# A change to a kernel

A Trainium2 kernel in raw Bass. Each change is traced through the code before it is run; then its result is given, and at the end why.

## The inputs

From the reference program:

~~~python
D_MODEL = 2048
BATCH = 1
SEQ = 256
DEPTH = 2
CHUNK = 64
N_MIXERS = 2
N_GDN_LAYERS = (DEPTH + 1) // 2
N_S5_LAYERS = DEPTH // 2
GDN_K_HEADS = 16
GDN_V_HEADS = 32
GDN_HEAD_K = 128
GDN_HEAD_V = 128
GDN_CONV = 4
GDN_KEY_DIM = GDN_K_HEADS * GDN_HEAD_K
GDN_VAL_DIM = GDN_V_HEADS * GDN_HEAD_V
GDN_CONV_DIM = 2 * GDN_KEY_DIM + GDN_VAL_DIM
GDN_PROJ_DIM = GDN_CONV_DIM + GDN_VAL_DIM + 2 * GDN_V_HEADS
S5_GROUP_CH = 16
S5_GROUPS = D_MODEL // S5_GROUP_CH
S5_STATE = 64
FF_DIM = 4 * D_MODEL
PLE_DIM = 256
NORM_EPS = 1e-6
L2_EPS = 1e-6
kernel_name = 'hybrid_gdn_s5_stream_encoder'
~~~

The reference program's inputs, by name, type and shape:

~~~text
x: float32 [1, 256, 2048]
p: float32 [2, 1, 256, 256]
norm_mix: float32 [2, 2048]
norm_mlp: float32 [2, 2048]
norm_ple: float32 [2, 2048]
norm_final: float32 [2048]
gdn_w_in: float32 [1, 2048, 12352]
gdn_conv_w: float32 [1, 4, 8192]
gdn_a_log: float32 [1, 32]
gdn_dt_bias: float32 [1, 32]
gdn_o_norm: float32 [1, 128]
gdn_w_out: float32 [1, 4096, 2048]
s5_w_in: float32 [1, 2048, 2048]
s5_lam_re: float32 [1, 128, 64]
s5_lam_im: float32 [1, 128, 64]
s5_log_step: float32 [1, 128]
s5_b_re: float32 [1, 128, 64, 16]
s5_b_im: float32 [1, 128, 64, 16]
s5_c_re: float32 [1, 128, 16, 64]
s5_c_im: float32 [1, 128, 16, 64]
s5_d: float32 [1, 2048]
s5_w_out: float32 [1, 2048, 4096]
mlp_w_up: float32 [2, 2048, 8192]
mlp_w_down: float32 [2, 8192, 2048]
ple_w_proj: float32 [2, 256, 2048]
ple_w_gate: float32 [2, 2048, 2048]
~~~

## The kernel

This version passes the check below. Parts that the changes do not touch are left out, as marked.

~~~python
import math
from contextlib import ExitStack
import concourse.bass as bass
from concourse import mybir
ALU = mybir.AluOpType
ACT = mybir.ActivationFunctionType
F32 = mybir.dt.float32
F32R = mybir.dt.float32r
def span(x, n):
    return slice(x, x + n) if isinstance(x, int) else bass.ds(x, n)
P = 128
NT = 256
D = 2048
KT = D // P
# ... lines 15 to 26 left out
UNITS = 32
# ... lines 28 to 39 left out
def trunk(nc, t, out):
    with ExitStack() as ctx:
        S = Sems(nc, ctx)
        def sb(name, shape, dt=F32, scope=ctx):
            return scope.enter_context(nc.sbuf_tensor(name, shape, dt))
        bank = [ctx.enter_context(nc.psum_tensor(f"bank{i}", [P, 512], F32)) for i in range(8)]
        acc = bank[0:2]
        A, B, C, Dk, E, F = bank[2:8]
# ... lines 48 to 84 left out
        ident, ones = consts[:, 0:128], consts[:, 128:256]
# ... lines 86 to 135 left out
        c_in = sb("c_in", [P, 2, 64], F32, g5)
        same_ch = sb("same_ch", [P, 64], F32, g5)
        sb("wp_stays", [P, 2, 2, P], F32, g5)
        b_pow = sb("b_pow", [P, 2, 2, 4, 32], F32, g5)
        c_pow = sb("c_pow", [P, 2, 2, 160], F32, g5)
        b_out = sb("b_out", [P, 512], F32, g5)
        r_out = sb("r_out", [P, 2, 2, 64], F32, g5)
        k_out = sb("k_out", [P, 224], F32, g5)
        powers = sb("powers", [P, 2, 4, 64], F32, g5)
        c_blk = sb("c_blk", [P, 2, 2, 64], F32, g5)
        d_blk = sb("d_blk", [P, 32], F32, g5)
        now = d_in[:, 8:32].rearrange("p (k a) -> p k a", a=2)
        g5.close()
        g6 = ExitStack()
        st = sb("st", [P, 4, 2, 64], F32, g6)
        x = sb("x", [P, 2, 2, 4, 64], F32, g6)
        x_sin = sb("x_sin", [P, 4, 2, 64], F32, g6)
        z5 = sb("z5", [P, 2, NT], F32, g6)
        uf = sb("uf", [P, 4, 4, 64], F32, g6)
        g6.close()
        gl = normed
        row_out = [raw[2 + g // 4][:, (g % 4) * 512:(g % 4 + 1) * 512] for g in range(8)]
        g2.close()
        h_dram = nc.dram_tensor("h_scratch", (P, KT, NT), F32, kind="Internal").ap()
        gc_dram = nc.dram_tensor("gc_scratch", (2, KH, 2 * P), F32, kind="Internal").ap()
        b_dram = nc.dram_tensor("b_scratch", (UNITS, P, 512), F32, kind="Internal").ap()
# ... lines 162 to 168 stand in the diff
        w_up_d = [t["mlp_w_up"][l].rearrange("(kt p) n -> p kt n", p=P) for l in range(2)]
        w_down_d = [t["mlp_w_down"][l].rearrange(split4, p=P, c=4) for l in range(2)]
        w_gate_d = [t["ple_w_gate"][l].rearrange("(kt p) n -> p kt n", p=P) for l in range(2)]
        w_pp_d = [t["ple_w_proj"][l].rearrange("(kt p) n -> p kt n", p=P) for l in range(2)]
        w_s5i_d = t["s5_w_in"][0].rearrange("(kt p) n -> p kt n", p=P)
        w_s5o_d = t["s5_w_out"][0].rearrange("(kt p) n -> p kt n", p=P)
        plan, n0, t0 = {}, GDN_CHUNKS, GDN_CHUNKS
        shapes = [("gout", 8, 4, 2)]
        for l in range(2):
            if l == 1:
                shapes += [("s5in", 4, 4, 4), ("s5out", 8, 4, 4)]
            for hf in range(2):
                shapes += [(f"up{l}{hf}", 8, 4, 4), (f"down{l}{hf}", 8, 4, 2)]
            shapes += [(f"ple{l}", 4, 4, 4)]
        for name, rounds, chunks, tiles in shapes:
            plan[name] = (n0, t0, rounds, chunks, tiles)
            n0 += rounds * chunks
            t0 += rounds * tiles
        N_CHUNKS = n0
        def landed_before(n):
            if n < GDN_CHUNKS:
                return n // 3 + 1
            m = n - GDN_CHUNKS
            return m // 4 + 1 + (GDN_CHUNKS // 3 if m % 4 < 3 else 0)
        def raw_slot(n):
            return n % 3 if n < GDN_CHUNKS else (n - GDN_CHUNKS) % 4
# ... lines 195 to 197 left out
        def load(sp, slot, src, split_done):
            if split_done is not None:
                sp.wait_ge(S("lo_ready"), split_done)
            sp.dma_start(raw[slot][:, :].rearrange("p (k n) -> p k n", k=KT), src).then_inc(S(f"raw_landed{slot}"), 16)
# ... lines 202 to 253 left out
        def norm_sum(eng, k):
            eng.wait_ge(S("sq_summed"), KT * (k + 1) + 1)
            eng.matmul(F[:, 0:NT], ones, sqb[:, 0, :], start=True, stop=True).then_inc(S("sq_summed"), 1)
        def norm_root(eng, k):
            eng.wait_ge(S("sq_summed"), 2 + KT * (k + 1))
            eng.activation(rms[:, :], F[:, 0:NT], ACT.Sqrt, scale=1.0 / D, bias=eps[:, 0:1]).then_inc(S("rms_root"), 1)
# ... lines 260 to 263 left out
        def s5_rounds(eng, tile):
            for j in range(4):
                tile(0, j)
            with eng.Fori(1, 3) as i:
                for j in range(4):
                    tile(i, j)
            for j in range(4):
                tile(3, j)
        def ahead(i, j, d):
            return not isinstance(i, int) or 0 <= 4 * i + j + d < KT
# ... lines 274 to 294 left out
        def one_of(d, v):
            return d[v] if isinstance(v, int) else d[bass.ds(v, 1)][0]
        def s5_weights(eng, m):
            n0 = plan["s5in"][0]
            if m < KT:
                src = w_s5i_d[:, :, m * P:(m + 1) * P]
            else:
                j = m - KT
                src = w_s5o_d[:, :, (j % 2) * D + (j // 2) * P:(j % 2) * D + (j // 2 + 1) * P]
            load(eng, m % 4, src, 4 * (n0 + m) - 12)
        block = ctx.enter_context(nc.Block())
        @block.sync
        def _(sp):
# ... lines 308 to 320 left out
                    step = 256 if c in (0, 3, 4, 5) else P
                    if c == 3:
                        sp.wait_ge(S("dec_ready"), r + 1)
                        sp.dma_start(gcr[:, :, :].rearrange("p (b h) q -> p b (h q)", b=2),
                                     gc_rows(r + 1)).then_inc(S("gcr_in"), 16)
                    load(sp, (4 + c) % 3, w_in_d[:, :, span(r * step + base, P)], 24 * r + 4 * (c + 2))
            for c in range(2):
                n = GDN_CHUNKS - 2 + c
                col = 8192 + 256 * (KH - 1) + P * c
                load(sp, n % 3, w_in_d[:, :, col:col + P], 4 * (n - 2))
            def gout_src(i, j):
                return w_gout_d[j % 2][:, :, span(i * 256 + (j // 2) * P, P)] if not isinstance(i, int) else \
                    w_gout_d[j % 2][:, :, (2 * i + j // 2) * P:(2 * i + j // 2 + 1) * P]
            for j in range(4):
                n = GDN_CHUNKS + j
                if j == 3:
                    sp.wait_ge(S("mid_lo"), 1 + KH)
                    sp.wait_ge(S("h_saved"), 16)
                    sp.dma_start(h[:, :, :], h_dram).then_inc(S("h_loaded"), 16)
                load(sp, j, gout_src(0, j), 4 * (n - 2))
            def s5_parameters(v):
                if not isinstance(v, int) or v:
                    sp.wait_ge(S("spread"), v)
                for ri, nm in enumerate(("re", "im")):
                    sp.dma_start(b_in[:, ri, :, :], one_of(t[f"s5_b_{nm}"][0].rearrange(
                        "(c r g) p e -> c (g p) r e", g=2, r=2), v)).then_inc(S("bc_in"), 16)
                    sp.dma_start(c_in[0:64, ri, :], one_of(t[f"s5_c_{nm}"][0].rearrange(
# ... lines 348 to 368 stand in the diff
                if name == "gout":
                    src = gout_src(i, j)
                elif name[:2] == "up":
                    src = w_up_d[int(name[2])][:, :, col(512, int(name[3]) * 4096 + j * P)]
                elif name[:4] == "down":
                    src = w_down_d[int(name[4])][2 * int(name[5]) + j % 2][:, :, col(256, (j // 2) * P)]
                elif name[:3] == "ple":
                    l = int(name[3])
                    src = w_gate_d[l][:, :, col(512, j * P)]
                elif name == "s5in":
                    src = w_s5i_d[:, :, col(512, j * P)]
                else:
                    src = w_s5o_d[:, :, col(256, (j % 2) * D + (j // 2) * P)]
                load(sp, j, src, i * 16 + (4 * (n0 + j) - (12 if name != "gout" else 8)))
                if name[:3] == "ple":
                    if l or not isinstance(i, int) or j >= 2:
                        sp.wait_ge(S("projected"), i * 4 + (16 * l + j - 1))
                    sp.dma_start(wp[:, j % 2, :, :], w_pp_d[l][:, :, col(512, j * P)]).then_inc(S(f"wp_in{j % 2}"), 16)
                if name in unit_of and j == 2:
                    s5_parameters(i + unit_of[name])
            for name, (n0, t0, rounds, chunks, tiles) in plan.items():
                first = 0
                if name == "ple0":
                    first = 1
                    for j in range(4):
                        sub_loads(name, 0, j)
                        if j == 1:
                            sp.wait_ge(S("C_ready"), UNITS)
                            sp.dma_start(pn[:, :, :], t["p"][0][0].rearrange("(b p) e -> p b e", p=P)).then_inc(S("p_in"), 16)
                if name == "s5in":
                    for j in range(4):
                        sub_loads(name, 0, j)
                    sp.wait_ge(S("b_saved"), 32 * UNITS)
                    sp.wait_ge(S("c_saved"), 16 * UNITS)
# ... lines 403 to 412 stand in the diff
                with sp.Fori(first, rounds) as i:
                    for j in range(4):
                        sub_loads(name, i, j)
                if name == "s5out":
                    sp.wait_ge(S("s5_lo"), 1 + KT)
                    sp.dma_start(pn[:, :, :], t["p"][1][0].rearrange("(b p) e -> p b e", p=P)).then_inc(S("p_in"), 16)
            for i in range(8):
                sp.wait_ge(S("row_ready"), i + 1)
                sp.dma_start(out[0].rearrange("(b p) d -> b p d", p=P)[i % 2][:, (i // 2) * 512:(i // 2 + 1) * 512],
                             row_out[i]).then_inc(S(f"stored{i % 2}"), 16)
            for a in range(2):
                sp.wait_ge(S(f"stored{a}"), 64)
        @block.tensor
        def _(pe):
            for name in ("sq_summed", "sq_summed"):
                pe.sem_inc(S(name), 1)
            def turn_x(src, again):
                for g in range(8):
                    bk = (C, Dk, E, F)[g % 4]
                    if g >= 4:
                        pe.wait_ge(*((S("h0_ready"), g - 3) if again else (S("act_ready0"), 2 * (g - 4) + 2)))
                    for a in range(2):
                        for b in range(2):
                            mm = pe.transpose(bk[:, a * NT + b * P:a * NT + (b + 1) * P],
                                              src[:, b, (2 * g + a) * P:(2 * g + a + 1) * P], ident)
                    mm.then_inc(S("x_turned"), 1)
            pe.wait_ge(S("lam_in"), 16 * LAM_PARAMS)
            pe.transpose(F[:, 0:P], rows[:, 3, :], ident)
            pe.wait_ge(S("steps_ready"), 1)
            pe.transpose(F[:, P:P + 64], rows[0:64, 4, :], ident[0:64, 0:64]).then_inc(S("vectors_turned"), 1)
            pe.wait_ge(S("params_in"), 16 * N_PARAMS)
            pe.transpose(A[:, 0:P], rows[:, 0, :], ident).then_inc(S("vectors_turned"), 1)
# ... lines 445 to 447 left out
            for i in (1, 2):
                mm = pe.transpose(A[:, i * P:(i + 1) * P], rows[:, i, :], ident)
# ... lines 450 to 467 left out
            def key_products(r):
                pe.wait_ge(S("qkn_ready"), r + 1)
                for b in range(2):
                    mm = pe.matmul(F[:, b * P:(b + 1) * P], kq[:, 1, b, :], kq[:, 1, b, :], start=True, stop=True)
                mm.then_inc(S("kk_done"), 1)
            kq = qkn[:, :, :].rearrange("p (a b) q -> p a b q", a=2)
            for n in range(4):
                for q in range(QUARTERS):
# ... lines 476 to 478 left out
                    if n == 2 and q == 1:
                        pe.wait_ge(S("setup_vectors"), 8)
                        pe.transpose(F[0:64, 0:P], ga[:, 0, :], ident).then_inc(S("gc_turned"), 1)
# ... lines 482 to 493 left out
            def four(bk, lhs, rhs, name, turn_=False):
                for m in range(4):
                    if turn_:
                        mm = pe.transpose(bk[:, m * P:(m + 1) * P], lhs[:, m, :], ident)
# ... lines 498 to 501 left out
            def core(r, s):
# ... lines 503 to 506 left out
                elif s == 1:
                    w("power_out", 4, 1)
                    four(C, PT, Pm, "power_done")
                    four(F, Pm, PT, "power_done")
                elif s == 2:
# ... lines 512 to 516 left out
                    four(F, P2, P2T, "power_done")
# ... lines 518 to 527 left out
                elif s == 4:
# ... lines 529 to 532 left out
                    for b in range(2):
                        mm = pe.transpose(E[:, b * P:(b + 1) * P], kq[:, 1, b, :], ident)
# ... lines 535 to 544 left out
                elif s == 7:
# ... lines 546 to 548 left out
                    four(F, L2, RT, "X_done")
# ... lines 550 to 553 left out
                elif s == 9:
                    w("RT_ready", 7, 6)
                    four(A, RT, None, "D_turned", True)
                    for m in range(4):
                        mm = pe.matmul(F[:, 64 * m:64 * m + 64], Mp[64:128, m, :], RT[64:128, m, 64:128],
# ... lines 559 to 562 left out
                    for b in range(2):
                        for hd in range(2):
                            mm = pe.transpose(Dk[:, (2 * b + hd) * P:(2 * b + hd + 1) * P], y[:, 2 + hd, b * P:(b + 1) * P], ident)
# ... lines 566 to 572 left out
                elif s == 11:
# ... lines 574 to 579 left out
                    for hd in range(2):
                        mm = pe.matmul(F[:, hd * P:(hd + 1) * P], Kbe[:, hd, :], RT[:, 2 + hd, :], start=True, stop=True)
# ... lines 582 to 608 left out
                elif s == 16:
                    w("osq_ready")
                    pe.matmul(E[:, :], ones, osq[:, :, :].rearrange("p m q -> p (m q)"), start=True, stop=True).then_inc(S("osum_done"), 1)
# ... lines 612 to 625 left out
            def turn_p(l):
                pe.wait_ge(S("p_in"), 16 * (l + 1))
                for e in range(2):
                    for b in range(2):
                        mm = pe.transpose(E[:, e * NT + b * P:e * NT + (b + 1) * P], pn[:, b, e * P:(e + 1) * P], ident)
                mm.then_inc(S("p_turned"), 1)
            def turn_c(v):
                pe.wait_ge(S("c_spread"), v + 1)
                if not isinstance(v, int) or v:
                    pe.wait_ge(S("c_copied"), v)
                for e in range(2):
                    mm = pe.transpose(A[:, e * P:(e + 1) * P], c_blk[:, e, :, :].rearrange("p g q -> p (g q)"), ident)
                mm.then_inc(S("c_turned"), 1)
            def turn_b_and_kernel(v):
                pe.wait_ge(S("B_ready"), v + 1)
                if not isinstance(v, int) or v:
                    pe.wait_ge(S("b_copied"), v)
                for a in range(2):
                    for ri in range(2):
                        mm = pe.transpose(C[:, (2 * a + ri) * P:(2 * a + ri + 1) * P],
                                          b_pow[:, a, ri, :, :].rearrange("p t q -> p (t q)"), ident)
                mm.then_inc(S("b_turned"), 1)
                pe.wait_ge(S("C_ready"), v + 1)
                if not isinstance(v, int) or v:
                    pe.wait_ge(S("k_copied"), v)
                for a in range(2):
                    for ri in range(2):
                        mm = pe.matmul(Dk[32 * a:32 * a + 32, 0:P], b_pow[:, a, ri, 0, :], c_pow[:, a, ri, 0:P],
# ... lines 654 to 660 stand in the diff
                for a in range(4):
                    for ri in range(2):
                        mm = pe.matmul((A, B)[j % 2][:, (2 * a + ri) * 64:(2 * a + ri + 1) * 64], m_b[:, j % 2, a, ri, :],
                                       uf[:, j, a, :], start=True, stop=True)
                mm.then_inc(S("v_done"), 1)
            def outputs(ct, i, j):
                pe.wait_ge(S(f"c_in{j % 2}"), i * 160 + 80 * (j // 2 + 1))
                pe.wait_ge(S("x_ready"), ct + 1)
                if not isinstance(ct, int) or ct >= 2:
                    pe.wait_ge(S("z_ready"), ct - 1)
                for a in range(4):
                    dst = (C, Dk)[j % 2][:, a * 64:(a + 1) * 64]
                    later = (C, Dk)[j % 2][:, a * 64 + 1:(a + 1) * 64]
                    pe.matmul(dst, m_t[:, j % 2, a, :], uf[:, j, a, :], start=True, stop=False)
# ... lines 675 to 680 stand in the diff
                    pe.wait_ge(S("s5_lo"), ct)
                for t_ in range(4):
                    for a in range(4):
                        mm = pe.matmul((E, F)[j % 2][32 * a:32 * a + 32, t_ * 64:(t_ + 1) * 64], ident[:, 32 * t_:32 * t_ + 32],
                                       z5[:, j % 2, a * 64:(a + 1) * 64], start=True, stop=True)
                mm.then_inc(S("z_turned"), 1)
            def back_one(i, j):
                return (i, j - 1) if j else (i - 1, 3)
            def s5_out_early(c, q):
                n0, t0 = plan["s5out"][0:2]
                pe.wait_ge(S("s5_lo"), 1 + QK * (q + 1))
                multiply(pe, n0 + c, q, c, c, mid, tile_free=t0 + c - 1 if q == 0 else None)
            def s5_in_tile(i, j):
                n0, t0 = plan["s5in"][0:2]
                ct = i * 4 + j
                state_inputs(ct, i, j)
                for q in range(QUARTERS):
                    if ahead(i, j, 3):
                        multiply(pe, ct + (n0 + 3), q, (j + 1) % 2, (j + 1) % 2, act, tile_free=ct + (t0 + 2) if q == 0 else None)
                    elif q < 2:
                        s5_out_early(*((0, 0), (0, 1), (1, 0), (1, 1), (0, 2), (1, 2))[2 * (j - 1) + q])
                    if q == 0 and ahead(i, j, -1):
# ... lines 703 to 708 stand in the diff
                        turn_p(1)
                        pe.wait_ge(S("pT_ready"), 2)
                if name == "s5in":
                    for q in range(QUARTERS):
                        pe.wait_ge(S("act_ready"), 1 + KT * norm_of[name] + QK * (q + 1))
                        multiply(pe, n0, q, 0, 0, act, tile_free=t0 - 1 if q == 0 else None)
                        if q == 1:
                            norm_sum(pe, norm_of[name])
# ... lines 717 to 722 stand in the diff
                        by_channel(ct, ct)
                    for c in range(2):
                        s5_out_early(c, 3)
                    continue
                def product_round(i):
                    for j in range(2 if name == "s5out" and isinstance(i, int) else 0, 4):
                        n = i * 4 + (n0 + j)
                        two = tiles == 2
                        tj = j // 2 if two else j
                        tau = i * tiles + (t0 + tj)
                        for q in range(QUARTERS):
                            if name in norm_of and j == 0 and isinstance(i, int):
                                pe.wait_ge(S("act_ready"), 1 + KT * norm_of[name] + QK * (q + 1))
                            if name == "gout" and j == 0 and q == 0:
                                pe.wait_ge(S("mid_lo"), 1 + KH)
                            if name[:4] == "down" and j == 0 and q == 0:
                                pe.wait_ge(S("hidden_lo"), 1 + 32 * (2 * int(name[4]) + int(name[5]) + 1))
                            multiply(pe, n, q, j % 2, tj % 2, act if tiles == 4 and name != "s5out" else mid,
                                     k0=KT * (j % 2) if two else 0, kend=2 * KT if two else KT,
                                     tile_free=tau - 1 if q == 0 and (not two or j % 2 == 0) else None)
                            if q == 1 and name in norm_of and j == 0 and isinstance(i, int):
                                norm_sum(pe, norm_of[name])
                        if name in unit_of and j == 0:
                            turn_c(i + unit_of[name])
                        if name in unit_of and j == 3:
                            turn_b_and_kernel(i + unit_of[name])
                        if name == "ple0" and j == 0 and isinstance(i, int):
                            turn_p(0)
                            pe.wait_ge(S("pT_ready"), 1)
                            pe.wait_ge(S("b_copied"), UNITS)
                            pe.wait_ge(S("k_copied"), UNITS)
# ... lines 754 to 768 left out
            for g in range(8):
# ... lines 770 to 773 left out
                for a in range(4):
                    mm = pe.transpose((A, B)[g % 2][:, a * P:(a + 1) * P], h[:, 4 * c4 + a, b * P:(b + 1) * P], ident)
                mm.then_inc(S("row_turned"), 1)
        @block.scalar
        def _(se):
# ... lines 779 to 786 left out
            def A_(dst, src, f=ACT.Copy, **kw):
                return se.activation(dst, src, f, **kw)
# ... lines 789 to 797 left out
            for dst, src, name in params:
                se.dma_start(dst, src, allow_slow_non_contiguous=dst.shape[-1] == 1).then_inc(S(name), 16)
            se.wait_ge(S("vectors_turned"), 1)
            link(A_(cf[:, 0:2, :].rearrange("p a b -> p (a b)"), F[:, 0:P]))
            A_(cf[:, 2, :], F[:, P:P + 64], ACT.Exp).then_inc(S("vectors_ready"), 1)
# ... lines 803 to 815 left out
            for kt in range(KT):
                se.wait_ge(S("x_turned"), kt // 2 + 1)
                A_(act[:, kt, 0:NT], (C, Dk, E, F)[kt // 2 % 4][:, (kt % 2) * NT:(kt % 2 + 1) * NT],
# ... lines 819 to 844 left out
            for g in range(8):
                se.wait_ge(S("x_turned"), 8 + g + 1)
                se.wait_ge(S("x_squared"), 2)
                A_(h0[:, 2 * g:2 * g + 2, :].rearrange("p k n -> p (k n)"), (C, Dk, E, F)[g % 4][:, :]).then_inc(S("h0_ready"), 1)
# ... lines 849 to 852 left out
            def gate_tanh(n, par, src, ready, v_ready, first=False):
# ... lines 854 to 856 left out
                A_(tanh[:, par, :], src, ACT.Tanh, scale=0.5).then_inc(S("tanh_ready"), 1)
# ... lines 858 to 870 left out
            def o_lengths(r):
                se.wait_ge(S("osum_done"), r + 1)
                A_(fl(orn), E[:, :], ACT.Ln, scale=1.0 / (128 * 128), bias=eps[:, 0:1]).then_inc(S("o_log"), 1)
# ... lines 874 to 891 left out
            for n in range(3):
                half_copy(se, n + 1, n, n % 2, first=n < 2)
                if n == 0:
                    se.wait_ge(S("gc_turned"), 1)
                    A_(gcT[0:64, :], F[0:64, 0:P]).then_inc(S("gc_turned_out"), 1)
# ... lines 897 to 906 left out
            def core(r, s):
# ... lines 908 to 923 left out
                elif s == 4:
                    w("kv_turned", 2, 1)
                    for hd in range(2):
                        mm = A_(Kbe[:, hd, :], E[:, P:2 * P], scale=col(H_BEXP + hd))
                    mm.then_inc(S("sides_ready"), 1)
                    for hd in range(2):
                        mm = A_(kd[:, hd, :], E[:, 0:P], scale=col(H_KD + hd))
# ... lines 931 to 936 left out
                elif s == 7:
# ... lines 938 to 940 left out
                    A_(fl(WT), F[:, :]).then_inc(S("WT_ready"), 1)
                elif s == 9:
# ... lines 943 to 946 left out
                    A_(corners(WT), F[0:64, 0:256]).then_inc(S("WT_ready"), 1)
# ... lines 948 to 954 left out
                elif s == 11:
                    w("chunk_done", 5, 2)
                    A_(fl(nW)[:, 0:256], F[:, 0:256], scale=-1.0).then_inc(S("sides_ready"), 1)
# ... lines 958 to 999 left out
            def head(r, last):
                for s in range(24):
                    ahead = {17: (17, 18, 19), 18: (), 19: ()}
                    for s_ in ahead.get(s, (s,)):
# ... lines 1004 to 1054 left out
            def unit_out(v):
                se.wait_ge(S("b_turned"), v + 1)
                if not isinstance(v, int) or v:
                    se.wait_ge(S("b_saved"), v * 32)
                A_(b_out[:, :], C[:, :]).then_inc(S("b_copied"), 1)
                se.wait_ge(S("k_done"), v + 1)
                if not isinstance(v, int) or v:
                    se.wait_ge(S("k_saved"), v * 16)
                A_(k_out[0:64, 96:224], Dk[0:64, 0:P]).then_inc(S("k_copied"), 1)
                se.wait_ge(S("C_ready"), v + 1)
                se.dma_start(one_of(c_dram, v), c_pow[:, :, :, 32:160].rearrange("p a r q -> p (a r) q")).then_inc(S("c_saved"), 16)
                se.wait_ge(S("b_copied"), v + 1)
                se.dma_start(one_of(b_dram, v), b_out[:, :]).then_inc(S("b_saved"), 16)
            def kernel_out(v):
                se.wait_ge(S("K_ready"), v + 1)
                se.dma_start(k_dram[idx(v * 64, 64)], k_out[0:64, :]).then_inc(S("k_saved"), 16)
            def c_turned_out(v):
                se.wait_ge(S("c_turned"), v + 1)
                if not isinstance(v, int) or v:
                    se.wait_ge(S("c_saved"), v * 16)
# ... lines 1075 to 1077 left out
            def rotations(v):
                se.wait_ge(S("turns_ready"), v + 1)
                if not isinstance(v, int) or v:
                    se.wait_ge(S("b_saved"), v * 32)
                fl2 = lambda a: a.rearrange("p a n -> p (a n)")
                A_(fl2(r_out[:, 0, :, :]), fl2(chunk_turns[:, :, :]), ACT.Abs).then_inc(S("turn_sized"), 1)
                A_(fl2(r_out[:, 1, :, :]), fl2(chunk_turns[:, :, :]), ACT.Sin, scale=TWO_PI)
                se.wait_ge(S("turn_sized"), v + 1)
                A_(fl2(r_out[:, 0, :, :]), fl2(r_out[:, 0, :, :]), ACT.Sin, scale=-TWO_PI,
                   bias=tcol[:, 5:6]).then_inc(S("rot_made"), 1)
                se.wait_ge(S("rot_made"), v + 1)
                se.dma_start(one_of(r_dram, v), r_out[:, :, :, :].rearrange("p s a n -> p s (a n)")).then_inc(S("b_saved"), 16)
            def s5_unit(i, name, j):
                v = i + unit_of[name]
                if j == 0 and (not isinstance(v, int) or v):
                    unit_out(v - 1)
                if j == 1:
                    c_turned_out(v)
                if j == 2:
                    rotations(v)
                    if not isinstance(v, int) or v:
                        kernel_out(v - 1)
            def gelu(step, ct, j):
                if step == 0:
                    se.wait_ge(S("y_done"), ct + 1)
                    if not isinstance(ct, int) or ct:
                        se.wait_ge(S("z_ready"), ct)
                    A_(gl[:, 0, :], (C, Dk)[j % 2][:, 0:NT], ACT.Square, scale=math.sqrt(0.044715)).then_inc(S("gelu_sq"), 1)
# ... lines 1106 to 1111 stand in the diff
                   scale=0.5).then_inc(S("s5_hi"), 1)
            def back(i, j, d):
                return (i, j - d) if j >= d else (i - 1, j - d + 4)
            def s5_tile(i, j):
                n0, t0 = plan["s5in"][0:2]
                ct = i * 4 + j
                if ahead(i, j, 2):
                    half_copy(se, ct + (n0 + 3), ct + (t0 + 2), j % 2)
                if ct + 6 < KT + 4:
                    s5_weights(se, ct + 6)
                for q in range(QUARTERS):
                    if ahead(i, j, 2):
                        split_hi(se, ct + (n0 + 4), q, j, i + landed_before(n0 + j + 4), par=j % 2)
                    if q == 2 and ahead(i, j, -1):
# ... lines 1126 to 1131 stand in the diff
                last_phase = name == list(plan)[-1]
                if name[:3] == "ple":
                    l = int(name[3])
                    if l:
                        se.wait_ge(S("p_turned"), 2)
                        A_(pT[:, :, :].rearrange("p e n -> p (e n)"), E[:, :]).then_inc(S("pT_ready"), 1)
                if name == "s5in":
                    with se.Fori(0, KT // 2) as i:
                        for a in range(2):
                            norm_hi(se, i * 2 + a, gain_of[name])
                    norm_root(se, norm_of[name])
                    for c in (1, 2, 3):
                        for q in range(QUARTERS):
# ... lines 1145 to 1150 stand in the diff
                        gelu(step, KT - 1, 3)
                    for j in (2, 3):
                        s5_hi(12 + j, 3, j)
                    continue
                full = rounds - 1 if last_phase else rounds
                def product_round(i):
                    for j in range(4):
                        splits(i, name, j)
                        if name in norm_of and j == 0 and isinstance(i, int):
                            norm_root(se, norm_of[name])
                        if name == "ple0" and j == 0 and isinstance(i, int):
                            se.wait_ge(S("p_turned"), 1)
                            A_(pT[:, :, :].rearrange("p e n -> p (e n)"), E[:, :]).then_inc(S("pT_ready"), 1)
                            unit_out(UNITS - 1)
                        if name == "ple0" and j == 2 and isinstance(i, int):
                            kernel_out(UNITS - 1)
                        if name in unit_of:
                            s5_unit(i, name, j)
                        if tiles == 4 or j % 2:
                            tile_post(name, i, j, j if tiles == 4 else j // 2)
                if name == "up00":
                    se.wait_ge(S("t_in"), 16)
                product_round(0)
                with se.Fori(1, full) as i:
                    product_round(i)
                if last_phase:
                    i = rounds - 1
# ... lines 1178 to 1187 left out
        def _(gp):
# ... lines 1189 to 1202 left out
            for dst, src in side:
                gp.dma_start(dst, src, allow_slow_non_contiguous=dst.shape[-1] == 1).then_inc(S("side_in"), 16)
# ... lines 1205 to 1224 left out
            TT(same_ch[0:64, 0:32], ident[0:64, 0:32], ident[0:64, 32:64], ALU.add)
# ... lines 1226 to 1328 left out
            with gp.Fori(1, UNITS) as v:
                s5_unit(v)
            kernel_diagonal(UNITS - 1)
# ... lines 1332 to 1334 left out
            def load_r(ct, j):
                for h in range(2):
                    gp.dma_start(m_r[:, j % 2, :, 2 * h:2 * h + 2, :].rearrange("p s a n -> p s (a n)"),
                                 one_of(r_dram, ct * 2 + h)).then_inc(S(f"r_in{j % 2}"), 16)
            def load_c(ct, j):
# ... lines 1340 to 1342 left out
                for back in range(4):
                    gp.dma_start(m_t[32 * back:32 * back + 32, j % 2, :, :],
                                 rows_[:, :, 32 * back:32 * back + P]).then_inc(S(f"c_in{j % 2}"), 16)
            gp.wait_ge(S("b_saved"), 32 * UNITS)
            gp.wait_ge(S("c_saved"), 16 * UNITS)
            gp.wait_ge(S("k_saved"), 16 * UNITS)
# ... lines 1349 to 1354 left out
            def s5_tile(i, j):
                ct = i * 4 + j
                a = j % 2
                if ahead(i, j, -1):
                    gp.wait_ge(S("x_ready"), ct)
                gp.wait_ge(S("scanned"), ct + 1)
                gp.tensor_tensor(x_sin[:, :, :, :], st[:, :, :, :], m_r[:, a, 1, :, :].unsqueeze(2).to_broadcast([P, 4, 2, 64]),
                                 ALU.mult).then_inc(S("st_read"), 1)
                gp.wait_ge(S("st_read"), ct + 1)
                gp.wait_ge(S("x_turned_by_cos"), ct + 1)
                if ahead(i, j, -1):
                    gp.wait_ge(S("y_done"), ct)
                gp.tensor_tensor(x[:, a, 0, :, :], x_cos[:, :, 0, :], x_sin[:, :, 1, :], ALU.subtract)
                gp.tensor_tensor(x[:, a, 1, :, :], x_cos[:, :, 1, :], x_sin[:, :, 0, :], ALU.add).then_inc(S("x_ready"), 1)
                if ahead(i, j, 2):
                    load_b(ct + 2, i, j)
                    load_r(ct + 2, j)
                if ahead(i, j, 1):
                    load_c(ct + 1, j + 1)
            s5_rounds(gp, s5_tile)
        @block.vector
        def _(ve):
# ... lines 1377 to 1387 left out
            link(TT(cf[:, 15, :], ident[:, 0:64], ident[:, 64:128], ALU.add))
# ... lines 1389 to 1415 left out
            for kt in range(KT):
                ve.wait_ge(S("x_hi"), 2 * (kt // 2) + 2)
                STT(act[:, kt, NT:2 * NT], (C, Dk, E, F)[kt // 2 % 4][:, (kt % 2) * NT:(kt % 2 + 1) * NT],
# ... lines 1419 to 1523 left out
            def key_matrix(r):
# ... lines 1525 to 1527 left out
                for m in range(4):
                    b = m // 2
                    last = STT(Mp[:, m, :], F[:, b * P:(b + 1) * P], hs[:, H_BETA + m:H_BETA + m + 1], dec[:, m, :],
# ... lines 1531 to 1546 left out
            def core(r, s):
                w = lambda name, k=1, o=1: ve.wait_ge(S(name), k * r + o)
                if s == 0:
                    w("power_out", 4, 1)
                    TT(RT[:, :, :], PT[:, :, :],
                       ident.unsqueeze(1).to_broadcast([P, 4, P]), ALU.add).then_inc(S("RT_ready"), 1)
                elif s == 1:
                    w("power_done", 5, 2)
                    ve.tensor_copy(fl(P2T), F[:, :]).then_inc(S("transposed_out"), 1)
                    TT(L1[:, :, :], Mp[:, :, :], ML1.unsqueeze(1).to_broadcast([P, 4, P]), ALU.mult).then_inc(S("L_ready"), 1)
                elif s in (2, 3, 4):
# ... lines 1558 to 1561 left out
                    if s == 2:
                        w("power_done", 5, 4)
                        ve.tensor_copy(fl(P4T), F[:, :]).then_inc(S("transposed_out"), 1)
# ... lines 1565 to 1694 left out
                else:
                    ve.wait_ge(S("h_updated"), 1 + i * 2 + (h_done[name] + tj))
                    sum_halves(ve, tau, a, summed[:, a, :])
                    ve.wait_ge(S("acc_freed"), tau + 1)
                    hv = h[:, span(i * 2 + tj, 1), :]
                    TT(hv, hv, summed[:, a, :], ALU.add).then_inc(S("h_updated"), 1)
                if name in feeds and feeds[name][1] is not None and (name != "s5out" or j % 2):
                    norm_lo(ve, feeds[name][0], i * 2 + j // 2, feeds[name][1])
                    norm_add(ve, feeds[name][0], i * 2 + j // 2)
                if name[:3] == "ple" and not (isinstance(i, int) and i * 4 + j < 2):
                    norm_add(ve, feeds[name][0], i * 4 + (j - 1))
            def gelu(step, ct, j):
                if step == 0:
                    ve.wait_ge(S("gelu_sq"), ct + 1)
                    STT(gl[:, 1, :], gl[:, 0, :], 1.0, (C, Dk)[j % 2][:, 0:NT], ALU.add, ALU.mult).then_inc(S("gelu_arg"), 1)
                else:
                    ve.wait_ge(S("gelu_tanh"), ct + 1)
                    if not isinstance(ct, int) or ct >= 2:
                        ve.wait_ge(S("z_turned"), ct - 1)
                    STT(z5[:, j % 2, :], gl[:, 0, :], 1.0, (C, Dk)[j % 2][:, 0:NT], ALU.add, ALU.mult).then_inc(S("z_ready"), 1)
            def s5_lo(ct, j):
                ve.wait_ge(S("s5_hi"), ct + 1)
                tok = lambda a: a.rearrange("p o (c t) -> p (o c) t", t=4)
                STT(tok(mid[:, idx(ct), NT:2 * NT]), (E, F)[j % 2][:, 0:NT].rearrange("p (t c) -> p c t", t=4), 0.5, tok(mid[:, idx(ct), 0:NT]).bitcast(F32), ALU.mult,
                    ALU.subtract).then_inc(S("s5_lo"), 1)
            def input_ready(ct, tau, par):
# ... lines 1721 to 1727 stand in the diff
                n0, t0 = plan["s5in"][0:2]
                ct = i * 4 + j
                a = j % 2
                split = lambda q: split_lo(ve, ct + (n0 + 4), q, j, j % 2) if ahead(i, j, 2) else None
                cos, sin = (m_r[:, a, k, :, :].unsqueeze(2).to_broadcast([P, 4, 2, 64]) for k in range(2))
                if ahead(i, j, 2):
                    input_ready(ct + 2, ct + (t0 + 2), j % 2)
                split(0)
                ve.wait_ge(S("v_done"), ct + 1)
                ve.wait_ge(S(f"r_in{a}"), i * 64 + 32 * (j // 2 + 1))
                V = (A, B)[a][:, :].rearrange("p (a r c) -> p a r c", a=4, r=2)
                TT(in_cos[:, :, :, :], V, cos, ALU.mult)
                TT(in_sin[:, :, :, :], V, sin, ALU.mult).then_inc(S("rotated_in"), 1)
                split(1)
                ve.wait_ge(S("rotated_in"), ct + 1)
                if ahead(i, j, -1):
                    ve.wait_ge(S("st_read"), ct)
                TT(st[:, :, 0, :], in_cos[:, :, 0, :], in_sin[:, :, 1, :], ALU.add)
                TT(st[:, :, 1, :], in_cos[:, :, 1, :], in_sin[:, :, 0, :], ALU.subtract).then_inc(S("st_ready"), 1)
                split(2)
                ve.wait_ge(S("st_ready"), ct + 1)
                for pr in range(4):
                    decay = s5v[:, 0, idx(ct * 4 + pr)].to_broadcast([P, 64])
                    for e in range(2):
                        last = ve.tensor_tensor_scan(st[:, pr, e, :], decay, st[:, pr, e, :], 0.0, ALU.mult, ALU.add)
                last.then_inc(S("scanned"), 1)
                split(3)
                ve.wait_ge(S("scanned"), ct + 1)
                if ahead(i, j, -1):
                    ve.wait_ge(S("x_ready"), ct)
                TT(x_cos[:, :, :, :], st[:, :, :, :], cos, ALU.mult).then_inc(S("x_turned_by_cos"), 1)
                if ahead(i, j, -1):
                    gelu(0, ct - 1, (j + 3) % 4)
                    gelu(1, ct - 1, (j + 3) % 4)
                if ahead(i, j, -2):
                    s5_lo(ct - 2, (j + 2) % 4)
# ... lines 1764 to 1769 left out
            for name, (n0, t0, rounds, chunks, tiles) in plan.items():
# ... lines 1771 to 1775 left out
                if name == "s5in":
# ... lines 1777 to 1786 left out
                    s5_rounds(ve, s5_tile)
# ... lines 1788 to 1830 left out
def kernel(**inputs):
# ... lines 1832 to 1837 left out
    for name in _INS + ["constants"]:
        a = _constants() if name == "constants" else _np.ascontiguousarray(inputs[name])
        arrays[f"in_{name}_dram"] = a
        tensors[name] = nc.dram_tensor(f"in_{name}_dram", a.shape, _mybir.dt.from_np(a.dtype), kind="ExternalInput").ap()
    out = nc.dram_tensor("out_0_dram", (1, NT, D), _mybir.dt.float32, kind="ExternalOutput").ap()
# ... lines 1843 to 1845 left out
~~~

## The check

Each version is built for the chip and then run in the instruction-level simulator with its race detector on. The run must end, and the outputs must be finite and agree with the reference within bounds. A version can fail by a data race, a semaphore race, a deadlock, NaN or inf, wrong values, a read of memory that it has not written, or a refusal by the build. The simulator fills memory that was never written with NaN and refuses most reads of bytes that still belong to an earlier tile.

## Change 1, to the kernel above

~~~diff
--- before.py
+++ after.py
@@ -162,7 +162,6 @@
         c_dram = nc.dram_tensor("c_scratch", (UNITS, P, 4, P), F32, kind="Internal").ap()
         r_dram = nc.dram_tensor("r_scratch", (UNITS, P, 2, P), F32, kind="Internal").ap()
         k_dram = nc.dram_tensor("k_scratch", (UNITS * 64, 224), F32, kind="Internal").ap()
-        u_dram = nc.dram_tensor("u_scratch", (KT, P, NT), F32, kind="Internal").ap()
         w_in_d = t["gdn_w_in"][0].rearrange("(kt p) n -> p kt n", p=P)
         split4 = "(c kt p) n -> c p kt n"
         w_gout_d = t["gdn_w_out"][0].rearrange(split4, p=P, c=2)
@@ -348,21 +347,6 @@
                         "(c g) e p -> c (g e) p", g=4), v)).then_inc(S("bc_in"), 16)
                 sp.dma_start(d_in[0:64, 0:1], one_of(t["s5_d"][0].rearrange("(c p o) -> c p o", p=64, o=1), v),
                              allow_slow_non_contiguous=True).then_inc(S("bc_in"), 16)
-            def store_u(ct, j):
-                sp.wait_ge(S("u_ready"), ct + 1)
-                sp.dma_start(one_of(u_dram, ct), u[:, j % 2, :, :].rearrange("p t c -> p (t c)")).then_inc(S("u_saved"), 16)
-            def load_uf(ct, j):
-                if not isinstance(ct, int) or ct >= 4:
-                    sp.wait_ge(S("y_done"), ct - 3)
-                sp.wait_ge(S("u_saved"), ct * 16 + 16)
-                src = one_of(u_dram, ct).rearrange("(a g) (t c) -> t g a c", g=32, t=4)
-                for back in range(4):
-                    sp.dma_start(uf[32 * back:32 * back + 32, j % 4, :, :], src[3 - back]).then_inc(S(f"u_in{j % 4}"), 16)
-            def s5_tile(i, j):
-                ct = i * 4 + j
-                if ahead(i, j, 2):
-                    store_u(ct + 2, j)
-                    load_uf(ct + 2, j + 2)
             def sub_loads(name, i, j):
                 n0 = plan[name][0]
                 col = lambda step, off: span(i * step + off, P) if not isinstance(i, int) else slice(i * step + off, i * step + off + P)
@@ -403,10 +387,6 @@
                     sp.wait_ge(S("k_saved"), 16 * UNITS)
                     for m in (4, 5):
                         s5_weights(sp, m)
-                    for ct in range(2):
-                        store_u(ct, ct)
-                        load_uf(ct, ct)
-                    s5_rounds(sp, s5_tile)
                     continue
                 if name in ("gout", "s5out"):
                     first = 1
@@ -654,7 +634,7 @@
                                        start=(ri == 0), stop=(ri == 1))
                 mm.then_inc(S("k_done"), 1)
             def state_inputs(ct, i, j):
-                pe.wait_ge(S(f"u_in{j}"), i * 64 + 64)
+                pe.wait_ge(S("u_copied"), ct + 1)
                 pe.wait_ge(S(f"b_in{j % 2}"), i * 32 + 16 * (j // 2 + 1))
                 if ahead(i, j, -2):
                     pe.wait_ge(S("rotated_in"), ct - 1)
@@ -675,6 +655,13 @@
                     pe.matmul(later, m_c[:, j % 2, a, 0, :], x[:, j % 2, 0, a, 0:63], start=False, stop=False)
                     mm = pe.matmul(later, m_c[:, j % 2, a, 1, :], x[:, j % 2, 1, a, 0:63], start=False, stop=True)
                 mm.then_inc(S("y_done"), 1)
+            def by_lag(ct, j):
+                pe.wait_ge(S("u_ready"), ct + 1)
+                for back in range(4):
+                    for a in range(4):
+                        mm = pe.matmul((E, F)[j % 2][32 * back:32 * back + 32, NT + a * 64:NT + (a + 1) * 64],
+                                       ident[:, 32 * a:32 * a + 32], u[:, j % 2, 3 - back, :], start=True, stop=True)
+                mm.then_inc(S("u_turned"), 1)
             def by_channel(ct, j):
                 pe.wait_ge(S("z_ready"), ct + 1)
                 if not isinstance(ct, int) or ct >= 2:
@@ -703,6 +690,8 @@
                         outputs(ct - 1, *back_one(i, j))
                     if q == 1 and ahead(i, j, -2):
                         by_channel(ct - 2, j)
+                    if q == 1 and ahead(i, j, 2):
+                        by_lag(ct + 2, j)
             for name, (n0, t0, rounds, chunks, tiles) in plan.items():
                 if name[:3] == "ple":
                     if name == "ple1":
@@ -717,6 +706,8 @@
                     for c in (1, 2):
                         for q in range(QUARTERS):
                             multiply(pe, n0 + c, q, c % 2, c % 2, act, tile_free=t0 + c - 1 if q == 0 else None)
+                            if q == 1:
+                                by_lag(c - 1, c - 1)
                     s5_rounds(pe, s5_in_tile)
                     outputs(KT - 1, 3, 3)
                     for ct in (KT - 2, KT - 1):
@@ -1106,6 +1097,11 @@
                 elif step == 1:
                     se.wait_ge(S("gelu_arg"), ct + 1)
                     A_(gl[:, 0, :], gl[:, 1, :], ACT.Tanh, scale=math.sqrt(2 / math.pi)).then_inc(S("gelu_tanh"), 1)
+            def by_lag_out(ct, j):
+                se.wait_ge(S("u_turned"), ct + 1)
+                if not isinstance(ct, int) or ct >= 4:
+                    se.wait_ge(S("y_done"), ct - 3)
+                A_(uf[:, j, :, :].rearrange("p a c -> p (a c)"), (E, F)[j % 2][:, NT:2 * NT]).then_inc(S("u_copied"), 1)
             def s5_hi(ct, i, j):
                 se.wait_ge(S("z_turned"), ct + 1)
                 A_(mid[:, idx(ct), 0:NT].rearrange("p o (c t) -> p (o c) t", t=4), (E, F)[j % 2][:, 0:NT].rearrange("p (t c) -> p c t", t=4),
@@ -1126,6 +1122,8 @@
                         gelu(0, ct - 1, (j + 3) % 4)
                 if ahead(i, j, -1):
                     gelu(1, ct - 1, (j + 3) % 4)
+                if ahead(i, j, 2):
+                    by_lag_out(ct + 2, (j + 2) % 4)
                 if ahead(i, j, -2):
                     s5_hi(ct - 2, *back(i, j, 2))
             for name, (n0, t0, rounds, chunks, tiles) in plan.items():
@@ -1145,6 +1143,9 @@
                             split_hi(se, n0 + c, q, c, landed_before(n0 + c), par=c % 2)
                         if c < 3:
                             half_copy(se, n0 + c, t0 + c - 1, c - 1)
+                        if c > 1:
+                            by_lag_out(c - 2, c - 2)
+                    by_lag_out(1, 1)
                     for ct in range(KT):
                         s5_tile(ct // 4, ct % 4)
                     for step in range(2):
@@ -1721,7 +1722,7 @@
                 sum_halves(ve, tau, par, summed[:, par, :])
                 ve.wait_ge(S("acc_freed"), tau + 1)
                 if not isinstance(ct, int) or ct >= 2:
-                    ve.wait_ge(S("u_saved"), ct * 16 - 16)
+                    ve.wait_ge(S("u_turned"), ct - 1)
                 by_turn = lambda a: a.rearrange("p (c t) -> p t c", t=4)
                 TT(u[:, par, :, :], by_turn(summed[:, par, :]), by_turn(rms[:, :]), ALU.mult).then_inc(S("u_ready"), 1)
             def s5_tile(i, j):
~~~

### Trace

1. The hunks in order.
   - `u_dram` goes.
   - SP's `store_u`, `load_uf` and `s5_tile` go, with semaphores `u_saved` and `u_in*`.
   - SP's s5in block loses the first two stores and loads and `s5_rounds(sp, ...)`.
   - `state_inputs` waits on `u_copied >= ct + 1`.
   - A new PE `by_lag` reads `u`, writes columns 256:512 of bank E or F, and increments `u_turned`.
   - `s5_in_tile` calls `by_lag(ct + 2, j)` at q == 1; the PE prologue calls it for 0 and 1.
   - A new ACT `by_lag_out` copies E/F to `uf[:, j]` and increments `u_copied`.
   - ACT's `s5_tile` calls it for ct+2; the ACT prologue calls it inside the c loop and once after.
   - `input_ready` waits on `u_turned >= ct - 1`.

2. Data mapping. The old DMA put `src[3 - back]` with "(a g) (t c) -> t g a c" into partitions 32*back. The new product with `ident[:, 32 * a:32 * a + 32]` selects channels 32a to 32a+31 of `u[:, j % 2, 3 - back, :]` and writes 32 rows by 64 columns at NT + 64a. `uf[32*back+g, a, c] = u[32a+g, 3-back, c]` in both. Columns end at 512, inside one bank, and the starts 0/32/64/96 are legal column tiles. ACT reads PSUM and writes SBUF, as its engine may. The mapping is right.

3. Reuse of `u`. Slot 0 is rewritten by `input_ready(2)`, which waits `u_turned >= 1`, so `by_lag(0)` is finished. For ct=15 the wait is 14, covering `by_lag(13)`, the same parity. Closed.

4. Banks E and F: can PE write while ACT or DVE reads? In a middle tile ct=6, PE runs `by_channel(4)` and then `by_lag(8)` into E. ACT runs `by_lag_out(8)`, waiting `u_turned >= 9`, before `s5_hi(4)`; `s5_lo(4)` waits on `s5_hi`. So both reads follow `by_lag(8)`. Before that, `by_channel(4)` waits `s5_lo >= 4`, which with the base of one seen in `1 + KT` covers index 2, the previous tile of E. The shared bank closes by ACT's order.

5. `norm_sum` uses F columns 0:256 early in s5in, and `norm_root` reads it. `u` is the product of `summed` and `rms`, so `u_ready` 2, needed by `by_lag(1)`, follows the root as far as the printed lines show. Closed.

6. ACT prologue by hand. The loop is `for c in (1, 2, 3)`, and `if c > 1:` stands at the level of `if c < 3:`, inside it.
   - c=1: no copy.
   - c=2: `by_lag_out(0, 0)`, `u_copied` 1.
   - c=3: `by_lag_out(1, 1)`, `u_copied` 2.
   - After the loop: `by_lag_out(1, 1)` again, `u_copied` 3.

   Its wait `u_turned >= 2` is already met, so nothing blocks it. The value is therefore one ahead: after `by_lag_out(k)` for k >= 2 it is k+2, not k+1.

7. What does the offset cost PE? `state_inputs(2)` waits for 3, already met by the duplicate. Is `uf` slot 2 filled by other order? PE's tile 1 ran `by_lag(3)`, which waits `u_ready >= 4`. That comes from `input_ready(3)`, whose `sum_halves` uses tau t0+3. ACT's `half_copy` of t0+3 opens its tile 1, after `by_lag_out(2)` at the end of its tile 0. The Trainium skill states that ScalarE's queue is strict FIFO and that updates attached to an engine instruction fire at completion. Taking `sum_halves` to need that half copy, as its name and the flow imply, tile 2 is ordered by this chain. The same chain serves the second write of slot 1: `by_lag(2)` needs `half_copy` of t0+2, issued after the duplicate, before `state_inputs(1)`.

8. Does the chain reach the last tile? For `state_inputs(ct)` it needs `by_lag(ct + 1)` in tile ct-1, so ct-1 <= 13. At ct=15, tile 14 has `ahead(3, 2, 2)`: 16 < 16 is false, so there is no `by_lag`. The wait is then `u_copied >= 16`, and the value 16 is reached after `by_lag_out(14)`, in ACT's tile 12. `by_lag_out(15)` is in ACT's tile 13.

9. Other waits PE passes before `state_inputs(15)`:
   - Tile 14 runs `outputs(13)`: `x_ready` 14 and `z_ready` 12, neither after that copy.
   - `by_channel(12)` waits `z_ready >= 13`, from `gelu(1, 12)`, which precedes `by_lag_out(15)` in ACT's tile 13. Its `s5_lo >= 12` covers index 10, whose `s5_hi(10)` lies in ACT's tile 12.
   - `s5_out_early(1, 0)` and `(1, 1)` use chunk n0+17, whose splits precede the copy in ACT's tile 13; their `tile_free` concerns t0+15, whose half copy opens that tile.
   - `rotated_in >= 14` comes from DVE tile 13, before its gelu.

   None follows `by_lag_out(15)`. PE reads `uf[:, 3]` for tile 15 while ACT's write of that slot is unordered with it. Without the duplicate, 16 would have meant exactly that copy. The body of `multiply` is left out, but its visible arguments name only these chunks and tiles.

10. A second place: SP used to wait `b_saved`, `c_saved` and `k_saved` before loading `uf`. `uf` is allocated after `g5.close()`, so it may lie over `c_pow` or `b_out`, which DMAs read. `by_lag_out(0)` runs before any printed wait of ACT on the final counts of those semaphores, since chunks n0 to n0+3 are loaded ahead of SP's waits. The exact addresses depend on left-out allocations, so this stays possible rather than shown.

11. Deadlock. ACT's `by_lag_out(ct + 2)` needs PE's tile ct q == 1, which needs `u_ready` from DVE's tile start and ACT splits of its previous tile; its `y_done >= ct - 1` is PE's tile ct-1. No cycle there. In the prologue, `by_lag(0)` needs `half_copy` of t0 at c=1, which waits for the first product. DVE's prologue is left out, so its part stays unchecked.

12. Weighing. Mapping, bank sharing and waits on `u` hold. The third prologue copy puts `u_copied` one ahead, and at tile 15 no other printed wait orders PE's read of `uf` slot 3 after ACT's copy. In time the copy probably lands first, so wrong values are less likely than a report of the unordered pair. The overlay of step 10 points the same way. The forecast is a data race.

Verdict before the run: it fails with a data race (chance of passing: 8 in 100).

### Result

The version failed with a data race.

~~~text
RaceCondition: Single-core race (core 0)
WRITE(uf) without proper synchronization with prior op READ(b_out) that updates b_saved to 1024, but this WRITE only waited on b_saved >= 1008. The prior op is SDMA packets on HWDGE queue of Activation (qActDynamicHW) engines 0,1,2,3,4,5,6,7,8,9,10,11,12,13,14,15 (#135 on engine 0).
Prior Instruction I-9604 : ACT DMACopy wait:S[b_copied]>=32 out=[dt.float32@b_scratch_set+2031616:[[512, 128], [1, 512]]] in=[dt.float32@b_out_set:[[512, 128], [1, 512]]] queue=qActDynamicHW mode=Copy oob_is_err=True cce_op=AluOpType.bypass single_packet=False ant_dge_precooked=True  update:S[b_saved]+=16
Current Instruction I-9941 : ACT Activation wait:S[u_turned]>=1 out=[dt.float32@uf_set:[[1024, 128], [1, 256]]] in=[dt.float32@bank6_set+256:[[512, 128], [1, 256]], 0, 1, 0] func=ActivationFunctionType.Copy  update:S[u_copied]++1
~~~

## Trying a fix

Step 10 found it: `by_lag_out(0, 0)` is the WRITE(uf), waiting only `u_turned>=1`, over `b_out`, whose last save brings `b_saved` to 1024. ACT needs SP's three final waits. Steps 6 to 9 found a second fault, the duplicate `by_lag_out(1, 1)`, mended too.

~~~diff
--- before.py
+++ after.py
@@ -1139,4 +1139,7 @@
                             norm_hi(se, i * 2 + a, gain_of[name])
                     norm_root(se, norm_of[name])
+                    se.wait_ge(S("b_saved"), 32 * UNITS)
+                    se.wait_ge(S("c_saved"), 16 * UNITS)
+                    se.wait_ge(S("k_saved"), 16 * UNITS)
                     for c in (1, 2, 3):
                         for q in range(QUARTERS):
@@ -1146,5 +1149,4 @@
                         if c > 1:
                             by_lag_out(c - 2, c - 2)
-                    by_lag_out(1, 1)
                     for ct in range(KT):
                         s5_tile(ct // 4, ct % 4)
~~~

The saves that the new waits count were issued by ACT before s5in, so the waits should not deadlock, and every write of `uf` now follows them. With one copy per index, `u_copied >= ct + 1` names exactly the copy of that tile, which also orders the reuse of E and F by `by_lag(ct + 2)`. The left-out DVE prologue and further overlays stay the main risk; a pass is likely. Chance of passing: 85 in 100.

The patched version passed the check.

The run confirms that the patched version passes, though it was not run on a chip. Both faults are cured in the code, but no run tested either hunk alone, so the need for the `c_saved` and `k_saved` waits and the race at tile 15 are not proven. The change is kept whole. The three waits stand before the `c = 1` splits, which do not write `uf`; they could stand as late as just before `by_lag_out(0, 0)`.

## Why change 1 failed

The deciding rule is the message's, and the Trainium skill's DMA page agrees: only the full semaphore count says that a transfer has finished, and that ACT issued it does not by itself order ACT's later writes after its read. Before the change, SP ran `sp.wait_ge(S("b_saved"), 32 * UNITS)` ahead of its first `load_uf`, and PE reached `uf` through `u_in`. SP still waits, but no longer writes `uf`.

For the second fault, the wait for `u_copied >= ct + 1` covers the copy of index `ct` only if each copy up to that one adds one and none of the earlier ones runs twice.

On a chip the read is unordered too, but the store is issued in ple0's first round, so whether data would really be lost is not settled.

The trace in hindsight. The forecast was right, but it led with another pair. Step 12 ranked the tile 15 read of `uf` first; the run stopped on step 10's overlay, which was ranked second.

Step 10 rested on left-out allocations, "possible rather than shown"; the message settles the `b_out` half, while `c_pow` stays open. Step 7 leaned on the unseen bodies of `half_copy` and `sum_halves`.

The extra `by_lag_out(1, 1)` does leave `u_copied` at 16 after `by_lag_out(14)`, and no run reported that race. The patched version drops the call, so there 16 means `by_lag_out(15)`.

To carry over. When a buffer's writer moves to another engine, list the old writer's earlier waits, above all full-count waits on DMAs that read a closed scope whose space the buffer may reuse, and find each one on the new path. Then count the semaphore's increments against every call, prologue included.
